# A change to a kernel

A Trainium2 kernel in Tile. Each change is traced through the code before it is run; then its result is given, and at the end why.

## The inputs

From the reference program:

~~~python
D_MODEL = 2048
BATCH = 1
SEQ = 256
DEPTH = 1
LRU_WIDTH = D_MODEL // 2
LRU_HEADS = 8
LRU_BLOCK = LRU_WIDTH // LRU_HEADS
LRU_CONV = 4
LRU_C = 8.0
N_HEADS = 8
N_KV_HEADS = 2
GQA = N_HEADS // N_KV_HEADS
HEAD_DIM = (D_MODEL - LRU_WIDTH) // N_HEADS
ATTN_WIDTH = N_HEADS * HEAD_DIM
KV_WIDTH = N_KV_HEADS * HEAD_DIM
MIX_WIDTH = LRU_WIDTH + ATTN_WIDTH
N_BRANCH = 3
CMP_BLOCK = 32
CMP_STRIDE = 16
SEL_BLOCK = 64
N_SEL = 16
N_LOCAL_SEL = 2
WINDOW = 512
Q_BLOCK = 128
IN_WIDTH = 2 * LRU_WIDTH + ATTN_WIDTH + 6 * KV_WIDTH + N_BRANCH * N_HEADS
D_FF = 3 * D_MODEL
FFN_CONV = 3
EPS = 1e-6
NEG_INF = -1e30
FORCE_SCORE = 1e4
kernel_name = 'hymba_rglru_nsa_convffn_block'
~~~

The reference program's inputs, by name, type and shape:

~~~text
x: float32 [1, 256, 2048]
g_mix: float32 [1, 2048]
w_in: float32 [1, 2048, 4632]
lru_conv_w: float32 [1, 4, 1024]
lru_conv_b: float32 [1, 1024]
lru_wa: float32 [1, 8, 128, 128]
lru_ba: float32 [1, 1024]
lru_wx: float32 [1, 8, 128, 128]
lru_bx: float32 [1, 1024]
lru_lambda: float32 [1, 1024]
cmp_pe_k: float32 [1, 32, 128]
cmp_w1_k: float32 [1, 4096, 128]
cmp_b1_k: float32 [1, 128]
cmp_w2_k: float32 [1, 128, 128]
cmp_pe_v: float32 [1, 32, 128]
cmp_w1_v: float32 [1, 4096, 128]
cmp_b1_v: float32 [1, 128]
cmp_w2_v: float32 [1, 128, 128]
g_lru_out: float32 [1, 1024]
g_attn_out: float32 [1, 1024]
w_out: float32 [1, 2048, 2048]
g_ffn: float32 [1, 2048]
w_up: float32 [1, 2048, 12288]
ffn_conv_w: float32 [1, 3, 6144]
ffn_conv_b: float32 [1, 6144]
w_down: float32 [1, 6144, 2048]
g_final: float32 [2048]
~~~

## The kernel

This version passes the check below.

~~~python
from collections import deque
from contextlib import ExitStack
import concourse.bass as bass
import concourse.tile as tile
from concourse import mybir
from concourse._compat import with_exitstack
from concourse.masks import make_causal_mask, make_identity
F32 = mybir.dt.float32
F32R = mybir.dt.float32r
AF = mybir.ActivationFunctionType
OP = mybir.AluOpType
AX = mybir.AxisListType
P = 128
S = 256
NB = S // P
D = 2048
KT = D // P
LRU = 1024
HEADS = 8
KVH = 2
GQA = HEADS // KVH
FF = 3 * D
NC = 15
CB = 32
CS = 16
EPS = 1e-6
NEG = -1e30
QSCALE = 128 ** -0.5
LOAD = 2048
PART = 1024
LOOK_LOAD = 5
LOOK_SPLIT = 2
FF_CUT = 3
TILE_NS = 655
TAIL = 8
C_X, C_G, C_Q, C_KC, C_VC, C_KS, C_VS, C_KW, C_VW, C_BG = (
    0, 1024, 2048, 3072, 3328, 3584, 3840, 4096, 4352, 4608)
class Part:
    def __init__(self, load, k0, nk, cols, mm, post):
        self.load, self.k0, self.nk, self.cols = load, k0, nk, cols
        self.mm, self.post, self.pre = mm, post, None
        self.hi = self.lo = None
class Lane:
    def __init__(self):
        self.tasks, self.due = deque(), 0
    def add(self, task):
        self.tasks.append(task)
    def run(self, now):
        while self.tasks and self.due <= now:
            try:
                self.due = max(self.due, now - TILE_NS) + next(self.tasks[0])
            except StopIteration:
                self.tasks.popleft()
    def drain(self):
        for t in self.tasks:
            for _ in t:
                pass
        self.tasks.clear()
@with_exitstack
def hymba_block(ctx, tc, x, g_mix, w_in, lru_conv_w, lru_conv_b, lru_wa, lru_ba, lru_wx, lru_bx, lru_lambda,
                cmp_pe_k, cmp_w1_k, cmp_b1_k, cmp_w2_k, cmp_pe_v, cmp_w1_v, cmp_b1_v, cmp_w2_v,
                g_lru_out, g_attn_out, w_out, g_ffn, w_up, ffn_conv_w, ffn_conv_b, w_down, g_final, out):
    nc = tc.nc
    PSUM = bass.MemoryType.PSUM
    pool = lambda name, bufs=1, **kw: ctx.enter_context(tc.tile_pool(name=name, bufs=bufs, **kw))
    cst = pool("cst")
    resp = pool("res")
    acts = pool("acts", 2 * KT // 4)
    rawp = pool("raw", 3)
    hip = pool("hi", 4)
    lop = pool("lo", 4)
    sm = pool("sm", 2)
    ev = pool("ev", 1)
    ps_mm = pool("ps_mm", 2, space=PSUM)
    ps_s = pool("ps_s", 2, space=PSUM)
    ps_t = pool("ps_t", 2, space=PSUM)
    mm = nc.tensor.matmul
    tt = nc.vector.tensor_tensor
    stt = nc.vector.scalar_tensor_tensor
    ts = nc.vector.tensor_scalar
    act = nc.scalar.activation
    ident = cst.tile([P, P], F32, name="ident")
    make_identity(nc, ident)
    xr = resp.tile([P, NB, D], F32, name="xr")
    x3 = x[0].rearrange("(b p) c -> p b c", p=P)
    def load_x(cg):
        nc.sync.dma_start(xr[:, :, cg * 512:(cg + 1) * 512], x3[:, :, cg * 512:(cg + 1) * 512])
    gm_row = cst.tile([KT, P], F32, name="gm_row")
    load_x(0)
    nc.scalar.dma_start(gm_row, g_mix[0].rearrange("(k p) -> k p", p=P))
    warm = rawp.tile([P, LOAD], F32, name="raw")[:, :256]
    nc.vector.memset(warm, 0.0)
    wps = ps_s.tile([P, 512], F32, name="s")
    for _ in range(6):
        mm(wps[:, :256], lhsT=warm[:, :P], rhs=warm, start=True, stop=True)
    mixctx, cmpctx = ExitStack(), ExitStack()
    mix = mixctx.enter_context(tc.tile_pool(name="mix", bufs=1))
    cmpp = cmpctx.enter_context(tc.tile_pool(name="cmpp", bufs=1))
    rows = cmpp.tile([98, P], F32, name="rows")
    frow = cmpp.tile([96, 2, P], F32, name="frow")
    perow = cmpp.tile([64, P], F32, name="perow")
    r128 = lambda v: v.rearrange("(k p) -> k p", p=P)
    def load_vectors():
        q = nc.gpsimd
        q.dma_start(perow[0:32], cmp_pe_k[0])
        q.dma_start(perow[32:64], cmp_pe_v[0])
        q.dma_start(rows[80:81], cmp_b1_k)
        q.dma_start(rows[81:82], cmp_b1_v)
        q.dma_start(rows[0:32], lru_conv_w[0].rearrange("t (k p) -> (t k) p", p=P))
        for r, v in ((32, lru_conv_b), (40, lru_ba), (48, lru_bx), (56, lru_lambda), (64, g_lru_out), (72, g_attn_out)):
            q.dma_start(rows[r:r + 8], r128(v[0]))
        q.dma_start(rows[82:98], r128(g_ffn[0]))
        q.dma_start(frow[:, 0], ffn_conv_w[0, 0:2].rearrange("t (k p) -> (t k) p", p=P))
        q.dma_start(frow[0:48, 1], r128(ffn_conv_w[0, 2]))
        q.dma_start(frow[48:96, 1], r128(ffn_conv_b[0]))
    load_vectors()
    ones = cst.tile([P, 1], F32, name="ones")
    nc.vector.memset(ones, 1.0)
    cmask = cst.tile([P, P], F32, name="cmask")
    make_causal_mask(nc, cmask, mask_val=NEG)
    cval = cst.tile([P, NB, NC], F32, name="cval")
    cneg = cst.tile([P, NB, NC], F32, name="cneg")
    nc.vector.memset(cval, 1.0)
    for b in range(NB):
        nc.gpsimd.affine_select(cval[:, b], cval[:, b], compare_op=OP.is_ge, fill=0.0, base=b * P - (CB - 1),
                                pattern=[[-CS, NC]], channel_multiplier=1)
    ts(cneg, cval, -1.0, -NEG, op0=OP.add, op1=OP.mult)
    gm = cst.tile([P, KT], F32, name="gm")
    vec = cst.tile([P, 98], F32, name="vec")
    fvec = cst.tile([P, 2, 96], F32, name="fvec")
    pe = cst.tile([P, 64], F32, name="pe")
    cols = lambda dst, src, n: (lambda t: (nc.tensor.transpose(t[:, :n], src, ident[:n, :n]),
                                           nc.vector.tensor_copy(dst, t[:, :n])))(ps_t.tile([P, 512], F32, name="pt"))
    cols(gm, gm_row, KT)
    conv_w = lambda tap, t: vec[:, tap * 8 + t:tap * 8 + t + 1]
    conv_b = lambda t: vec[:, 32 + t:33 + t]
    g_lru = lambda t: vec[:, 64 + t:65 + t]
    g_att = lambda t: vec[:, 72 + t:73 + t]
    g_ff = lambda t: vec[:, 82 + t:83 + t]
    f_w = lambda tap, t: fvec[:, tap // 2, (tap % 2) * 48 + t:(tap % 2) * 48 + t + 1]
    f_b = lambda t: fvec[:, 1, 48 + t:49 + t]
    def inv_sqrt(v, y):
        w = v.shape[-1]
        r = sm.tile([P, w], F32, name="rms_r")
        t = sm.tile([P, w], F32, name="rms_t")
        nc.vector.reciprocal(r, v)
        act(r, r, AF.Sqrt)
        if w == 1:
            stt(t, r, v, r, op0=OP.mult, op1=OP.mult)
        else:
            tt(t, r, r, op=OP.mult)
            tt(t, t, v, op=OP.mult)
        ts(t, t, -0.5, 1.5, op0=OP.mult, op1=OP.add)
        tt(y, r, t, op=OP.mult)
    def inv_rms(total, n, name):
        v = sm.tile(total.shape, F32, name="rms_v")
        y = cst.tile(total.shape, F32, name=name)
        ts(v, total, 1.0 / n, EPS, op0=OP.mult, op1=OP.add)
        inv_sqrt(v, y)
        return y
    def across(rs, name):
        t = ps_t.tile([P, 512], F32, name="pt")
        for b in range(NB):
            mm(t[:, b * P:(b + 1) * P], lhsT=rs[:, b:b + 1].to_broadcast([P, P]), rhs=ident, start=True, stop=True)
        r = cst.tile([P, S], F32, name=name)
        nc.vector.tensor_copy(r, t[:, :S])
        return r
    def over_pair(r):
        return r.unsqueeze(1).to_broadcast([P, 2, S])
    def split_new():
        return acts.tile([P, 4, 2, S], F32R, name="act")
    def scratch_new():
        return split_new().bitcast(F32)
    def two_parts(dst, src, gain=None):
        hi, lo = dst[:, 0], dst[:, 1]
        if gain is None:
            act(hi, src, AF.Copy)
            tt(lo, src, hi.bitcast(F32), op=OP.subtract)
        else:
            act(hi, src, AF.Copy, scale=gain)
            stt(lo, src, gain, hi.bitcast(F32), op0=OP.mult, op1=OP.subtract)
    def transpose_in(cg, g, dst):
        for pair in range(2):
            t = ps_t.tile([P, 512], F32, name="pt")
            for j in range(2):
                c = cg * 512 + (pair * 2 + j) * P
                for b in range(NB):
                    nc.tensor.transpose(t[:, j * S + b * P:j * S + (b + 1) * P], xr[:, b, c:c + P], ident)
            for j in range(2):
                i = pair * 2 + j
                two_parts(dst[:, i], t[:, j * S:(j + 1) * S], g(cg * 4 + i))
    junk = cst.tile([P, 512], mybir.dt.bfloat16, name="junk")
    def squares(dst, cg):
        for b in range(NB):
            act(junk, xr[:, b, cg * 512:(cg + 1) * 512], AF.Square, accum_out=dst[:, b, cg:cg + 1])
    parts = []
    lanes = {n: Lane() for n in ("x", "att", "lru", "gate")}
    def group(w, c0, ncols, kts, mm_fn, post, cuts=None, row0=0):
        part_k = PART // ncols
        load_k = LOAD // ncols // part_k * part_k
        cuts = cuts or [min(load_k, kts - k) for k in range(0, kts, load_k)]
        state, mine = {}, []
        for i, n in enumerate(cuts):
            k = sum(cuts[:i])
            src = w[row0 + k * P:row0 + (k + n) * P, c0:c0 + ncols].rearrange("(k p) c -> p k c", p=P)
            ld = {"src": src, "n": n, "cols": ncols, "k0": k, "tile": None, "room": None}
            for j in range(0, n, part_k):
                m = min(part_k, n - j)
                mine.append(Part(ld, k + j, m, ncols, (mm_fn, state, kts), post if k + j + m == kts else None))
        parts.extend(mine)
        return mine
    def emit_load(ld):
        size = ld["n"] * ld["cols"]
        room, at = ld["room"] or ({}, 0)
        t = room["t"] if at else rawp.tile([P, LOAD], F32, name="raw")
        room["t"] = t
        ld["tile"] = t[:, at:at + size].rearrange("p (k c) -> p k c", k=ld["n"])
        nc.sync.dma_start(ld["tile"], ld["src"])
    def emit_split(p):
        if p.pre:
            p.pre()
        i = p.k0 - p.load["k0"]
        src = p.load["tile"][:, i:i + p.nk].rearrange("p k c -> p (k c)")
        hi = hip.tile([P, PART], F32R, name="hi")
        lo = lop.tile([P, PART], F32R, name="lo")
        n = p.nk * p.cols
        act(hi[:, :n], src, AF.Copy)
        tt(lo[:, :n], src, hi[:, :n].bitcast(F32), op=OP.subtract)
        p.hi = hi[:, :n].rearrange("p (k c) -> p k c", k=p.nk)
        p.lo = lo[:, :n].rearrange("p (k c) -> p k c", k=p.nk)
    def run_stream():
        il = isp = 0
        now = 0
        for i, p in enumerate(parts):
            while il < len(parts) and il <= i + LOOK_LOAD:
                if parts[il].load["tile"] is None:
                    emit_load(parts[il].load)
                if il in on_load:
                    on_load[il]()
                il += 1
            while isp < len(parts) and isp <= i + (1 if i < 9 else LOOK_SPLIT if i < len(parts) - 9 else 3):
                emit_split(parts[isp])
                isp += 1
            fn, state, kts = p.mm
            for j in range(p.nk):
                fn(p, j, p.k0 + j, state, kts)
                now += TILE_NS * p.cols // 256
                if p.post and j == p.nk - 1:
                    p.post(state)
                for lane in lanes.values():
                    lane.run(now)
    on_load = {}
    def mm_weights_still(src):
        def fn(p, j, k, st, kts):
            if k == 0:
                st["ps"] = ps_mm.tile([P, 2, 512], F32, name="mm")
            a = src(k)
            last = k == kts - 1
            for m in range(2):
                o = st["ps"][:, m]
                wh, wl = p.hi[:, j, m * P:(m + 1) * P], p.lo[:, j, m * P:(m + 1) * P]
                both = lambda: mm(o, lhsT=wh, rhs=a.rearrange("p a s -> p (a s)"), start=k == 0, stop=last)
                if not last:
                    both()
                mm(o[:, S:], lhsT=wl, rhs=a[:, 0], start=False, stop=False)
                if last:
                    both()
        return fn
    def halves(dst, ps):
        t = ev.tile([P, 2, S], F32, name="ev")
        nc.scalar.copy(t, ps[:, :, S:])
        tt(dst, ps[:, :, :S], t, op=OP.add)
    def normed(a, rs):
        nc.gpsimd.tensor_tensor(a, a, over_pair(shared[rs]), op=OP.mult)
    def mm_weights_move(src):
        def fn(p, j, k, st, kts):
            if k == 0:
                st["ps"] = ps_mm.tile([P, 2, 512], F32, name="mm")
            for b in range(NB):
                moving(st["ps"][:, b, :p.cols], src(k), b, p, j, k, kts)
        return fn
    def moving(o, a, b, p, j, k, kts, keep=lambda ins: ins):
        h, l = a[:, 0, b * P:(b + 1) * P], a[:, 1, b * P:(b + 1) * P]
        keep(mm(o, lhsT=h, rhs=p.hi[:, j], start=k == 0, stop=False))
        mm(o, lhsT=h, rhs=p.lo[:, j], start=False, stop=False)
        mm(o, lhsT=l, rhs=p.hi[:, j], start=False, stop=k == kts - 1)
    xT = []
    xss = cst.tile([P, NB, 4], F32, name="xss")
    shared = {}
    def ready_x(cg):
        xT.append(split_new())
        transpose_in(cg, lambda k: gm[:, k:k + 1], xT[cg])
    def norm_x():
        for cg in range(4):
            squares(xss, cg)
            yield 2000
        cols(pe, perow, 64)
        cols(vec, rows, 98)
        cols(fvec[:, 0], frow[:, 0], 96)
        cols(fvec[:, 1], frow[:, 1], 96)
        tot = sm.tile([P, NB], F32, name="tot")
        nc.vector.tensor_reduce(tot, xss, axis=AX.X, op=OP.add)
        shared["rs"] = inv_rms(tot, D, "rs")
        yield 3000
        shared["rsb"] = across(shared["rs"], "rsb")
        rsq = cst.tile([P, S], F32, name="rsbq")
        nc.vector.tensor_scalar_mul(rsq, shared["rsb"], QSCALE)
        shared["rsbq"] = rsq
        rsh = cst.tile([P, NB], F32, name="rsh")
        nc.vector.tensor_scalar_mul(rsh, shared["rs"], 0.5)
        shared["rsh"] = rsh
        blocks(0)
        yield 1000
        blocks(1)
    tiles_of = lambda src: (lambda k: src[k // 4][:, k % 4])
    still_x, move_x = mm_weights_still(tiles_of(xT)), mm_weights_move(tiles_of(xT))
    kcat = mix.tile([P, KVH, 2, S], F32, name="kcat")
    vnat = [mix.tile([P, NB, 2, 256], F32R, name=f"vnat{i}") for i in range(2)]
    qT = mix.tile([P, HEADS, S], F32, name="qT")
    gates = mix.tile([P, NB, 24], F32, name="gates")
    kcmp = mix.tile([P, KVH * NC], F32, name="kcmp")
    vcmp = [mix.tile([NC, KVH, P], F32R, name=f"vcmp{i}") for i in range(2)]
    kvc = cmpp.tile([P, 2, KVH, S], F32, name="kvc")
    w2 = cmpp.tile([P, 2, P], F32, name="w2")
    kbs = [cmpp.tile([P, CB, 2, KVH * NC], F32R, name=f"kbs{i}") for i in range(2)]
    NST = 4 * KVH * NC
    def post_cmp_in(which):
        def post(st):
            halves(kvc[:, which], st["ps"])
        return post
    def blocks(which):
        nc.gpsimd.tensor_tensor(kvc[:, which], kvc[:, which], over_pair(shared["rsb"]), op=OP.mult)
        src = kvc[:, which].rearrange("p v (n l) -> p l v n", l=CS)
        kb = cmpp.tile([P, CB, KVH * NC], F32, name="kb")
        dst = kb.rearrange("p l (v n) -> p l v n", v=KVH)
        for half in range(2):
            for v in range(KVH):
                off = pe[:, which * CB + half * CS:which * CB + (half + 1) * CS]
                nc.gpsimd.tensor_tensor(dst[:, half * CS:(half + 1) * CS, v], src[:, :, v, half:half + NC],
                                        off.unsqueeze(2).to_broadcast([P, CS, NC]), op=OP.add)
        act(kbs[which][:, :, 0], kb, AF.Copy)
        tt(kbs[which][:, :, 1], kb, kbs[which][:, :, 0].bitcast(F32), op=OP.subtract)
    def mm_cmp(which):
        def fn(p, j, k, st, kts):
            if k % 2:
                return
            if k == 0:
                st["ps"] = ps_s.tile([P, 512], F32, name="s")
            o = st["ps"][:NST, :2 * P]
            w = kbs[which][:, k:k + 2].rearrange("p l a n -> p (l a n)")
            for m, src in enumerate((p.hi, p.lo)):
                mm(o, lhsT=w, rhs=src[:, j:j + 2].rearrange("p k c -> p (k c)"), start=k == 0 and m == 0,
                   stop=k == kts - 2 and m == 1)
        return fn
    def post_cmp(which):
        n = KVH * NC
        def post(st):
            lanes["x"].add(finish_cmp(st["ps"]))
        def finish_cmp(ps):
            ho = cmpp.tile([NST, 2 * P], F32, name="ho")
            nc.vector.tensor_copy(ho, ps[:NST, :2 * P])
            yield 2000
            t = ps_t.tile([P, 512], F32, name="pt")
            nc.tensor.transpose(t[:, :NST], ho[:, P:], ident[:NST, :NST])
            nc.tensor.transpose(t[:, :NST // 2], ho[:NST // 2, :P], ident[:NST // 2, :NST // 2])
            h = cmpp.tile([P, n], F32, name="h")
            nc.vector.tensor_reduce(h, t[:, :NST].rearrange("p (a n) -> p n a", a=4), axis=AX.X, op=OP.add)
            hT = cmpp.tile([P, n], F32, name="hT")
            act(hT, h, AF.Gelu_apprx_tanh, bias=vec[:, 80 + which:81 + which])
            yield 4000
            t = ps_t.tile([P, 512], F32, name="pt")
            if which == 0:
                mm(t[:, :n], lhsT=w2[:, 0], rhs=hT, start=True, stop=True)
                nc.vector.tensor_copy(kcmp, t[:, :n])
            else:
                for v in range(KVH):
                    o = t[:NC, v * P:(v + 1) * P]
                    mm(o, lhsT=hT[:, v * NC:(v + 1) * NC], rhs=w2[:, 1], start=True, stop=True)
                src = t[:NC, :KVH * P].rearrange("p (v d) -> p v d", v=KVH)
                act(vcmp[0], src, AF.Copy)
                tt(vcmp[1], src, vcmp[0].bitcast(F32), op=OP.subtract)
                cmpctx.close()
                open_mixers()
        return post
    def post_keys(br):
        def post(st):
            halves(kcat[:, :, br], st["ps"])
            normed(kcat[:, :, br], "rsb")
        return post
    def post_values(br):
        def post(st):
            for b in range(NB):
                src, rs = st["ps"][:, b, :256], shared["rs"][:, b:b + 1]
                act(vnat[0][:, b, br], src, AF.Copy, scale=rs)
                stt(vnat[1][:, b, br], src, rs, vnat[0][:, b, br].bitcast(F32), op0=OP.mult, op1=OP.subtract)
            if br == 1:
                for b in range(NB):
                    act(gates[:, b], st["ps"][:, b, 256:280], AF.Tanh, scale=shared["rsh"][:, b:b + 1])
                ts(gates, gates, 0.5, 0.5, op0=OP.mult, op1=OP.add)
        return post
    def post_q(i):
        def post(st):
            q = qT[:, 2 * i:2 * i + 2]
            halves(q, st["ps"])
            normed(q, "rsbq")
            if i % 2 == 1:
                yA.append(split_new())
                for b in range(NB):
                    lanes["att"].add(attention(i // 2, b))
        return post
    yA, yL = [], []
    att_sq = cst.tile([P, S], F32, name="att_sq")
    late = {}
    def open_mixers():
        late["at"] = mixctx.enter_context(tc.tile_pool(name="at", bufs=1))
        late["lr"] = mixctx.enter_context(tc.tile_pool(name="lr", bufs=1))
        lam = vec[:, 56:64]
        t = [sm.tile([P, 8], F32, name=f"sp{i}") for i in range(4)]
        sp = cst.tile([P, 8], F32, name="sp")
        stt(t[0], lam, -1.0, lam, op0=OP.mult, op1=OP.max)
        act(t[0], t[0], AF.Exp, scale=-1.0)
        ts(t[1], t[0], 2.0, None, op0=OP.add)
        nc.vector.reciprocal(t[1], t[1])
        tt(t[1], t[0], t[1], op=OP.mult)
        tt(t[2], t[1], t[1], op=OP.mult)
        ts(t[3], t[2], 1.0 / 17, None, op0=OP.mult)
        for n in (15, 13, 11, 9, 7, 5, 3):
            stt(t[3], t[3], 1.0 / n, t[2], op0=OP.add, op1=OP.mult)
        stt(t[3], t[3], 1.0, t[1], op0=OP.add, op1=OP.mult)
        ts(t[0], lam, -1.0, 0.0, op0=OP.mult, op1=OP.max)
        stt(sp, t[3], 2.0, t[0], op0=OP.mult, op1=OP.add)
        late["sp2"] = cst.tile([P, 8], F32, name="sp2")
        late["sp4n"] = cst.tile([P, 8], F32, name="sp4n")
        late["vh"] = cst.tile([P, 16], F32, name="vh")
        nc.vector.tensor_scalar_mul(late["sp2"], sp, 2.0)
        nc.vector.tensor_scalar_mul(late["sp4n"], sp, -4.0)
        nc.vector.tensor_scalar_mul(late["vh"], vec[:, 40:56], 0.5)
    def attention(g, b):
        at = late["at"]
        nk = b + 1
        qs = slice(b * P, (b + 1) * P)
        nm = sm.tile([P, GQA, 2], F32, name="nm")
        tot = sm.tile([P, GQA, 3], F32, name="at_tot")
        cf = sm.tile([P, GQA, 3], F32, name="cf")
        c = ps_s.tile([P, 512], F32, name="s")
        c4 = c[:, :GQA * 16].rearrange("p (h n) -> p h n", h=GQA)[:, :, :NC]
        for h in range(GQA):
            mm(c4[:, h], lhsT=qT[:, g * GQA + h, qs], rhs=kcmp[:, g * NC:(g + 1) * NC], start=True, stop=True)
        pc = at.tile([P, GQA, NC], F32, name="pc")
        cm = sm.tile([P, GQA], F32, name="cm")
        tt(pc, c4, cneg[:, b].unsqueeze(1).to_broadcast([P, GQA, NC]), op=OP.add)
        nc.vector.tensor_reduce(cm, pc, axis=AX.X, op=OP.max)
        tt(pc, pc, cm.unsqueeze(2).to_broadcast([P, GQA, NC]), op=OP.subtract)
        act(pc, pc, AF.Exp)
        nc.vector.tensor_reduce(tot[:, :, 0], pc, axis=AX.X, op=OP.add)
        tt(pc, pc, cval[:, b].unsqueeze(1).to_broadcast([P, GQA, NC]), op=OP.mult)
        yield 700
        w = nk * P
        hpb = 2 // nk
        pr = at.tile([P, GQA, 2, S], F32, name="pr")
        for h0 in range(0, GQA, hpb):
            s = ps_s.tile([P, 512], F32, name="s")
            s4 = s.rearrange("p (h r k) -> p h r k", h=hpb, r=2)
            for i in range(hpb):
                mm(s4[:, i], lhsT=qT[:, g * GQA + h0 + i, qs], rhs=kcat[:, g, :, :w], start=True, stop=True)
            diag = s4[:, :, :, w - P:].rearrange("p h r k -> p (h r) k")
            tt(diag, diag, cmask.unsqueeze(1).to_broadcast([P, hpb * 2, P]), op=OP.add)
            nc.vector.tensor_reduce(nm[:, h0:h0 + hpb], s4, axis=AX.X, op=OP.max, negate=True)
            for i in range(hpb):
                for r in range(2):
                    act(pr[:, h0 + i, r, :w], s4[:, i, r], AF.Exp, bias=nm[:, h0 + i, r:r + 1],
                        accum_out=tot[:, h0 + i, r + 1:r + 2])
            yield 1400
        yield 1000
        nc.vector.reciprocal(cf, tot)
        tt(cf, cf, gates[:, b, g * GQA * 3:(g + 1) * GQA * 3].rearrange("p (h r) -> p h r", r=3), op=OP.mult)
        tt(pc, pc, cf[:, :, 0:1].to_broadcast([P, GQA, NC]), op=OP.mult)
        for r in range(2):
            for h in range(GQA):
                ts(pr[:, h, r, :w], pr[:, h, r, :w], cf[:, h, r + 1:r + 2], None, op0=OP.mult)
            yield 1500
        o = ps_s.tile([P, 512], F32, name="s")
        steps = [(r, k) for r in range(2) for k in range(nk)] + [None]
        before = None
        def weigh(job, first, last):
            kp, p, v = job
            mm(o, lhsT=v[0], rhs=p[0][:kp], start=first, stop=False)
            mm(o, lhsT=v[0], rhs=p[1][:kp], start=False, stop=False)
            mm(o, lhsT=v[1], rhs=p[0][:kp], start=False, stop=last)
        for n, step in enumerate(steps):
            t = ps_t.tile([P, 512], F32, name="pt")
            kp = P if step else NC
            for h in range(GQA):
                src = pr[:, h, step[0], step[1] * P:(step[1] + 1) * P] if step else pc[:, h]
                nc.tensor.transpose(t[:kp, h * P:(h + 1) * P], src, ident)
            pT = [at.tile([P, 512], F32R, name=f"pT{n % 2}{i}") for i in range(2)]
            act(pT[0][:kp], t[:kp], AF.Copy)
            tt(pT[1][:kp], t[:kp], pT[0][:kp].bitcast(F32), op=OP.subtract)
            if before:
                weigh(before, n == 1, False)
            before = kp, pT, [v[:, step[1], step[0], g * P:(g + 1) * P] if step else c[:, g] for v, c in zip(vnat, vcmp)]
            yield 2000
        weigh(before, False, True)
        yield 900
        sq = at.tile([P, 512], F32R, name="pT00").bitcast(F32)
        act(sq, o, AF.Square)
        for h in range(GQA):
            two_parts(yA[g][:, h, :, qs], o[:, h * P:(h + 1) * P], g_att(g * GQA + h))
        nc.gpsimd.tensor_tensor(sq[:, :256], sq[:, :256], sq[:, 256:], op=OP.add)
        nc.gpsimd.tensor_tensor(sq[:, :P], sq[:, :P], sq[:, P:256], op=OP.add)
        if g == 0:
            nc.gpsimd.tensor_copy(att_sq[:, qs], sq[:, :P])
        else:
            nc.gpsimd.tensor_tensor(att_sq[:, qs], att_sq[:, qs], sq[:, :P], op=OP.add)
        yield 1500
        if g == 1 and b == NB - 1:
            yield 5000
            shared["rsA"] = channel_rms(att_sq, "rsA")
    def channel_rms(sq, name):
        t = ps_t.tile([P, 512], F32, name="pt")
        for b in range(NB):
            mm(t[:, b:b + 1], lhsT=sq[:, b * P:(b + 1) * P], rhs=ones, start=True, stop=True)
        tot = sm.tile([P, NB], F32, name="tot")
        nc.vector.tensor_copy(tot, t[:, :NB])
        return inv_rms(tot, LRU, name)
    lru_sq = cst.tile([P, S], F32, name="lru_sq")
    halfway = []
    gated = []
    def post_lru_x(i):
        def post(st):
            xp = late["lr"].tile([P, 2, S + 3], F32, name="xp")
            nc.gpsimd.memset(xp[:, :, 0:3], 0.0)
            halves(xp[:, :, 3:], st["ps"])
            normed(xp[:, :, 3:], "rsb")
            lanes["lru"].add(lru(i, xp))
        return post
    def lru(i, xp):
        lr = late["lr"]
        if i % 2 == 0:
            halfway.append(scratch_new())
        mine = halfway[i // 2][:, (i % 2) * 2:(i % 2) * 2 + 2]
        q, iu = mine[:, :, 0], mine[:, :, 1]
        u, r, e = (lr.tile([P, 2, S], F32, name=n) for n in ("u", "r", "e"))
        wg = lr.tile([P, 2, 2, P], F32, name="wg")
        nc.gpsimd.dma_start(wg[:, 0], lru_wa[0, 2 * i:2 * i + 2].rearrange("h p e -> p h e"))
        nc.gpsimd.dma_start(wg[:, 1], lru_wx[0, 2 * i:2 * i + 2].rearrange("h p e -> p h e"))
        for m in range(2):
            t = 2 * i + m
            nc.gpsimd.tensor_scalar(u[:, m], xp[:, m, 0:S], conv_w(0, t), conv_b(t), op0=OP.mult, op1=OP.add)
            for tap in range(1, 4):
                stt(u[:, m], xp[:, m, tap:tap + S], conv_w(tap, t), u[:, m], op0=OP.mult, op1=OP.add)
            yield 1500
        yield 700
        for m in range(2):
            t = 2 * i + m
            gp = ps_t.tile([P, 512], F32, name="pt")
            for j in range(2):
                mm(gp[:, j * S:(j + 1) * S], lhsT=wg[:, j, m], rhs=u[:, m], start=True, stop=True)
            act(r[:, m], gp[:, :S], AF.Tanh, scale=0.5, bias=late["vh"][:, t:t + 1])
            act(iu[:, m], gp[:, S:], AF.Tanh, scale=0.5, bias=late["vh"][:, 8 + t:9 + t])
            act(e[:, m], r[:, m], AF.Exp, scale=late["sp4n"][:, t:t + 1], bias=late["sp4n"][:, t:t + 1])
            act(r[:, m], r[:, m], AF.Tanh, scale=late["sp2"][:, t:t + 1], bias=late["sp2"][:, t:t + 1])
            yield 1300
        stt(q, e, 1.0, r, op0=OP.add, op1=OP.mult)
        stt(iu, iu, 1.0, u, op0=OP.add, op1=OP.mult)
        yield 1300
    def post_lru_g(i):
        def post(st):
            gt = late["lr"].tile([P, 2, S], F32, name=f"gt{i}")
            halves(gt, st["ps"])
            normed(gt, "rsb")
            gated.append(gt)
            if i == 3:
                lanes["lru"].add(recurrence())
        return post
    def recurrence():
        room = scratch_new()
        ms = [room[:, :, h] for h in range(2)]
        for m, w in zip(ms, halfway):
            stt(m, w[:, :, 0], 2.0, w[:, :, 0], op0=OP.subtract, op1=OP.mult)
            nc.gpsimd.tensor_scalar(w[:, :, 0], w[:, :, 0], -1.0, 1.0, op0=OP.mult, op1=OP.add)
        yield 2600
        for m in ms:
            act(m, m, AF.Sqrt, scale=-0.25)
        yield 1500
        for m, w in zip(ms, halfway):
            tt(w[:, :, 1], w[:, :, 1], m, op=OP.mult)
            yield 1500
            for j in range(4):
                nc.vector.tensor_tensor_scan(m[:, j], w[:, j, 0], w[:, j, 1], 0.0, op0=OP.mult, op1=OP.add)
            yield 2000
        for gt in gated:
            act(gt, gt, AF.Gelu_apprx_tanh)
        yield 2000
        for i, gt in enumerate(gated):
            tt(gt, gt, ms[i // 2][:, (i % 2) * 2:(i % 2) * 2 + 2], op=OP.mult)
            if i % 2 == 0:
                yL.append(split_new())
            for m in range(2):
                two_parts(yL[i // 2][:, (i % 2) * 2 + m], gt[:, m], g_lru(2 * i + m))
            yield 1500
            for m in range(2):
                if i == 0 and m == 0:
                    nc.gpsimd.tensor_tensor(lru_sq, gt[:, 0], gt[:, 0], op=OP.mult)
                else:
                    nc.gpsimd.tensor_tensor(gt[:, m], gt[:, m], gt[:, m], op=OP.mult)
                    nc.gpsimd.tensor_tensor(lru_sq, lru_sq, gt[:, m], op=OP.add)
            yield 1000
        yield 5000
        shared["rsL"] = channel_rms(lru_sq, "rsL")
    hT = []
    hss = cst.tile([P, NB, 4], F32, name="hss")
    def post_out(kind, cg):
        def post(st):
            if cg == 0 and kind == 1:
                for lane in lanes.values():
                    lane.drain()
                mixctx.close()
            sl = slice(cg * 512, (cg + 1) * 512)
            for b in range(NB):
                stt(xr[:, b, sl], st["ps"][:, b], shared["rsL" if kind else "rsA"][:, b:b + 1], xr[:, b, sl], op0=OP.mult, op1=OP.add)
            if kind == 1:
                hT.append(split_new())
                transpose_in(cg, g_ff, hT[cg])
                squares(hss, cg)
                if cg == 3:
                    tot = sm.tile([P, NB], F32, name="tot")
                    nc.vector.tensor_reduce(tot, hss, axis=AX.X, op=OP.add)
                    shared["rsb2"] = across(inv_rms(tot, D, "rs2"), "rsb2")
                    late["ff"] = ctx.enter_context(tc.tile_pool(name="ff", bufs=2))
                    late["gf"] = pool("tail").tile([P, D], F32, name="gf")
                    nc.gpsimd.dma_start(late["gf"], bass.AP(tensor=g_final.tensor, offset=g_final.offset, ap=[[0, P], [1, D]]))
        return post
    FT = FF // P // FF_CUT
    aT = []
    fss = cst.tile([P, NB, 4], F32, name="fss")
    def post_up_u(t0):
        def post(st):
            ff = late["ff"]
            up = ff.tile([P, 2, S + 2], F32, name="up")
            cv = ff.tile([P, 2, S], F32, name="cv")
            nc.gpsimd.memset(up[:, :, 0:2], 0.0)
            halves(up[:, :, 2:], st["ps"])
            normed(up[:, :, 2:], "rsb2")
            for m in range(2):
                t = t0 + m
                ts(cv[:, m], up[:, m, 0:S], f_w(0, t), None, op0=OP.mult)
                stt(cv[:, m], up[:, m, 1:1 + S], f_w(1, t), cv[:, m], op0=OP.mult, op1=OP.add)
                stt(cv[:, m], up[:, m, 2:2 + S], f_w(2, t), cv[:, m], op0=OP.mult, op1=OP.add)
                act(cv[:, m], cv[:, m], AF.Gelu_apprx_tanh, bias=f_b(t))
            normed(cv, "rsb2")
            late["cv"] = cv
        return post
    def post_up_v(t0):
        def post(st):
            cv = late["cv"]
            i = t0 % FT
            if i % 4 == 0:
                aT.append(split_new())
            v = late["ff"].tile([P, 2, S], F32, name="v")
            halves(v, st["ps"])
            tt(v, v, cv, op=OP.mult)
            two_parts(aT[t0 // 4][:, i % 4:i % 4 + 2].rearrange("p k a s -> p a k s"), v)
        return post
    def post_down(piece, cg):
        sl = slice(cg * 512, (cg + 1) * 512)
        def post(st):
            tt(xr[:, :, sl], st["ps"], xr[:, :, sl], op=OP.add)
            if piece == FF_CUT - 1:
                squares(fss, cg)
                for b in range(NB):
                    nc.gpsimd.tensor_tensor(xr[:, b, sl], xr[:, b, sl], late["gf"][:, sl], op=OP.mult)
                if cg == 2:
                    nc.vector.tensor_reduce(fpre, fss[:, :, :3], axis=AX.X, op=OP.add)
                    ts(fpre, fpre, 1.0 / D, EPS, op0=OP.mult, op1=OP.add)
                    act(junk[:, 0:1], ones, AF.Sqrt)
        return post
    fpre = cst.tile([P, NB], F32, name="fpre")
    def mm_tail(p, j, k, st, kts):
        if k == 0:
            st["ps"] = [ps_s.tile([P, 512], F32, name="s") for _ in range(NB)]
            st["rest"] = []
        rest = k >= kts - TAIL
        def one(b, p, j, k):
            moving(st["ps"][b], last_act(k), b, p, j, k, kts, tc.keep_in_program_order)
        one(0, p, j, k)
        if rest:
            st["rest"].append((p, j, k))
        else:
            one(1, p, j, k)
        if k == kts - 1:
            finish(0, st)
            for q in st["rest"]:
                one(1, *q)
            finish(1, st)
    def finish(b, st):
        sl = slice(3 * 512, 4 * 512)
        h = xr[:, b, sl]
        v = sm.tile([P, 1], F32, name="fin_v")
        rs = sm.tile([P, 1], F32, name="fin_rs")
        tt(h, st["ps"][b], h, op=OP.add)
        act(junk, h, AF.Square, accum_out=fss[:, b, 3:4])
        ts(v, fss[:, b, 3:4], 1.0 / D, fpre[:, b:b + 1], op0=OP.mult, op1=OP.add)
        inv_sqrt(v, rs)
        o3 = out[0].rearrange("(b p) c -> p b c", p=P)
        act(xr[:, b, 0:512], xr[:, b, 0:512], AF.Copy, scale=rs)
        nc.vector.tensor_scalar_mul(xr[:, b, 512:1024], xr[:, b, 512:1024], rs)
        nc.sync.dma_start(o3[:, b, 0:1024], xr[:, b, 0:1024])
        act(xr[:, b, 1024:1536], xr[:, b, 1024:1536], AF.Copy, scale=rs)
        stt(h, h, rs, late["gf"][:, sl], op0=OP.mult, op1=OP.mult)
        nc.scalar.dma_start(o3[:, b, 1024:], xr[:, b, 1024:])
    wi, wo, wu, wd = w_in[0], w_out[0], w_up[0], w_down[0]
    def by_turns(a, b):
        n = len(parts) - len(a) - len(b)
        parts[n:] = [p for pair in zip(a, b) for p in pair]
    gk = group(wi, C_KC, 256, KT, still_x, post_cmp_in(0), cuts=[2, 2, 4, 4, 4])
    gv = group(wi, C_VC, 256, KT, still_x, post_cmp_in(1), cuts=[4, 4, 4, 4])
    by_turns(gk[1:], gv)
    for cg in range(4):
        gk[cg + (cg > 0)].pre = lambda cg=cg: ready_x(cg)
    at = 0
    for p in parts:
        at = at if at % LOAD else 0
        if not at:
            room = {}
        p.load["room"] = (room, at)
        at += p.nk * p.cols
    group(wi, C_KS, 256, KT, still_x, post_keys(0))
    by_turns(group(wi, C_KW, 256, KT, still_x, post_keys(1)),
             group(cmp_w1_k[0], 0, P, CB, mm_cmp(0), post_cmp(0)))
    by_turns(group(wi, C_VS, 256, KT, move_x, post_values(0)),
             group(cmp_w1_v[0], 0, P, CB, mm_cmp(1), post_cmp(1)))
    group(wi, C_VW, 280, KT, move_x, post_values(1))
    for i in range(4):
        group(wi, C_Q + i * 256, 256, KT, still_x, post_q(i))
    for i in range(4):
        group(wi, C_X + i * 256, 256, KT, still_x, post_lru_x(i))
    for i in range(4):
        group(wi, C_G + i * 256, 256, KT, still_x, post_lru_g(i))
    for kind, src, row0 in ((0, yA, LRU), (1, yL, 0)):
        for cg in range(4):
            group(wo, cg * 512, 512, LRU // P, mm_weights_move(tiles_of(src)), post_out(kind, cg), row0=row0)
    still_h = mm_weights_still(tiles_of(hT))
    for piece in range(FF_CUT):
        for t0 in range(piece * FT, (piece + 1) * FT, 2):
            group(wu, t0 * P, 256, KT, still_h, post_up_u(t0))
            group(wu, FF + t0 * P, 256, KT, still_h, post_up_v(t0))
        last_act = lambda k, base=piece * FT // 4: aT[base + k // 4][:, k % 4]
        for cg in range(4):
            end = piece == FF_CUT - 1 and cg == 3
            group(wd, cg * 512, 512, FT, mm_tail if end else mm_weights_move(last_act),
                  None if end else post_down(piece, cg), row0=piece * FT * P)
    for cg in range(1, 4):
        on_load[2 * cg] = lambda cg=cg: load_x(cg)
    on_load[0] = lambda: lanes["x"].add(norm_x())
    lanes["x"].due = 6 * 4 * TILE_NS
    w2_load = lambda: [nc.gpsimd.dma_start(w2[:, i], w[0]) for i, w in enumerate((cmp_w2_k, cmp_w2_v))]
    on_load[9] = w2_load
    run_stream()
_INS = ['x', 'g_mix', 'w_in', 'lru_conv_w', 'lru_conv_b', 'lru_wa', 'lru_ba', 'lru_wx', 'lru_bx', 'lru_lambda',
        'cmp_pe_k', 'cmp_w1_k', 'cmp_b1_k', 'cmp_w2_k', 'cmp_pe_v', 'cmp_w1_v', 'cmp_b1_v', 'cmp_w2_v',
        'g_lru_out', 'g_attn_out', 'w_out', 'g_ffn', 'w_up', 'ffn_conv_w', 'ffn_conv_b', 'w_down', 'g_final']
_OUTS = [((1, S, D), 'float32')]
def kernel(**inputs):
    import numpy as _np
    import concourse.bacc as _bacc
    from concourse.bass_utils import run_bass_kernel_spmd as _run
    nc = _bacc.Bacc("TRN2", target_bir_lowering=False, num_devices=1)
    arrays, args = {}, []
    for name in _INS:
        a = _np.ascontiguousarray(inputs[name])
        arrays[f"in_{name}_dram"] = a
        args.append(nc.dram_tensor(f"in_{name}_dram", a.shape, mybir.dt.from_np(a.dtype), kind="ExternalInput").ap())
    for i, (shape, dtype) in enumerate(_OUTS):
        args.append(nc.dram_tensor(f"out_{i}_dram", shape, mybir.dt.from_np(_np.dtype(dtype)), kind="ExternalOutput").ap())
    with tile.TileContext(nc, schedule_with_timeline_sim=True) as tc:
        hymba_block(tc, *args)
    r = _run(nc, [arrays], core_ids=[0])
    return r.results[0]["out_0_dram"]
~~~

## The check

Each version is built for the chip and then run in the instruction-level simulator with its race detector on. The run must end, and the outputs must be finite and agree with the reference within bounds. A version can fail by a data race, a semaphore race, a deadlock, NaN or inf, wrong values, a read of memory that it has not written, or a refusal by the build. The simulator fills memory that was never written with NaN and refuses most reads of bytes that still belong to an earlier tile. Tile gives a tile its slot at its first write; tiles of one tag take their slots in the order in which the code first writes them, while other ready work may be reordered; a deadlock over slots is found when the kernel is built.

## Change 1, to the kernel above

~~~diff
--- before.py
+++ after.py
@@ -250,6 +250,18 @@
                 for lane in lanes.values():
                     lane.run(now)
     on_load = {}
+    def mm_weights_still_plain(src):
+        def fn(p, j, k, st, kts):
+            if k == 0:
+                st["ps"] = ps_mm.tile([P, 2, 512], F32, name="mm")
+            a = src(k)
+            for m in range(2):
+                o = st["ps"][:, m, :S]
+                wh, wl = p.hi[:, j, m * P:(m + 1) * P], p.lo[:, j, m * P:(m + 1) * P]
+                mm(o, lhsT=wh, rhs=a[:, 0], start=k == 0, stop=False)
+                mm(o, lhsT=wh, rhs=a[:, 1], start=False, stop=False)
+                mm(o, lhsT=wl, rhs=a[:, 0], start=False, stop=k == kts - 1)
+        return fn
     def mm_weights_still(src):
         def fn(p, j, k, st, kts):
             if k == 0:
@@ -313,7 +325,7 @@
         yield 1000
         blocks(1)
     tiles_of = lambda src: (lambda k: src[k // 4][:, k % 4])
-    still_x, move_x = mm_weights_still(tiles_of(xT)), mm_weights_move(tiles_of(xT))
+    still_x, move_x = mm_weights_still_plain(tiles_of(xT)), mm_weights_move(tiles_of(xT))
     kcat = mix.tile([P, KVH, 2, S], F32, name="kcat")
     vnat = [mix.tile([P, NB, 2, 256], F32R, name=f"vnat{i}") for i in range(2)]
     qT = mix.tile([P, HEADS, S], F32, name="qT")
@@ -326,7 +338,7 @@
     NST = 4 * KVH * NC
     def post_cmp_in(which):
         def post(st):
-            halves(kvc[:, which], st["ps"])
+            nc.vector.tensor_copy(kvc[:, which], st["ps"][:, :, :S])
         return post
     def blocks(which):
         nc.gpsimd.tensor_tensor(kvc[:, which], kvc[:, which], over_pair(shared["rsb"]), op=OP.mult)
@@ -384,11 +396,12 @@
         return post
     def post_keys(br):
         def post(st):
-            halves(kcat[:, :, br], st["ps"])
-            normed(kcat[:, :, br], "rsb")
-        return post
+            tt(kcat[:, :, br], st["ps"][:, :, :S], over_pair(shared["rsb"]), op=OP.mult)
+        return post
+    ready = set()
     def post_values(br):
         def post(st):
+            ready.add(br)
             for b in range(NB):
                 src, rs = st["ps"][:, b, :256], shared["rs"][:, b:b + 1]
                 act(vnat[0][:, b, br], src, AF.Copy, scale=rs)
@@ -400,9 +413,7 @@
         return post
     def post_q(i):
         def post(st):
-            q = qT[:, 2 * i:2 * i + 2]
-            halves(q, st["ps"])
-            normed(q, "rsbq")
+            tt(qT[:, 2 * i:2 * i + 2], st["ps"][:, :, :S], over_pair(shared["rsbq"]), op=OP.mult)
             if i % 2 == 1:
                 yA.append(split_new())
                 for b in range(NB):
@@ -436,6 +447,8 @@
         nc.vector.tensor_scalar_mul(late["sp4n"], sp, -4.0)
         nc.vector.tensor_scalar_mul(late["vh"], vec[:, 40:56], 0.5)
     def attention(g, b):
+        while "at" not in late:
+            yield TILE_NS
         at = late["at"]
         nk = b + 1
         qs = slice(b * P, (b + 1) * P)
@@ -477,8 +490,10 @@
         tt(pc, pc, cf[:, :, 0:1].to_broadcast([P, GQA, NC]), op=OP.mult)
         for r in range(2):
             for h in range(GQA):
-                ts(pr[:, h, r, :w], pr[:, h, r, :w], cf[:, h, r + 1:r + 2], None, op0=OP.mult)
+                (nc.gpsimd.tensor_scalar if r else ts)(pr[:, h, r, :w], pr[:, h, r, :w], cf[:, h, r + 1:r + 2], None, op0=OP.mult)
             yield 1500
+        while len(ready) < 2:
+            yield TILE_NS
         o = ps_s.tile([P, 512], F32, name="s")
         steps = [(r, k) for r in range(2) for k in range(nk)] + [None]
         before = None
@@ -530,8 +545,7 @@
         def post(st):
             xp = late["lr"].tile([P, 2, S + 3], F32, name="xp")
             nc.gpsimd.memset(xp[:, :, 0:3], 0.0)
-            halves(xp[:, :, 3:], st["ps"])
-            normed(xp[:, :, 3:], "rsb")
+            tt(xp[:, :, 3:], st["ps"][:, :, :S], over_pair(shared["rsb"]), op=OP.mult)
             lanes["lru"].add(lru(i, xp))
         return post
     def lru(i, xp):
@@ -567,8 +581,7 @@
     def post_lru_g(i):
         def post(st):
             gt = late["lr"].tile([P, 2, S], F32, name=f"gt{i}")
-            halves(gt, st["ps"])
-            normed(gt, "rsb")
+            tt(gt, st["ps"][:, :, :S], over_pair(shared["rsb"]), op=OP.mult)
             gated.append(gt)
             if i == 3:
                 lanes["lru"].add(recurrence())
@@ -728,11 +741,13 @@
     group(wi, C_KS, 256, KT, still_x, post_keys(0))
     by_turns(group(wi, C_KW, 256, KT, still_x, post_keys(1)),
              group(cmp_w1_k[0], 0, P, CB, mm_cmp(0), post_cmp(0)))
-    by_turns(group(wi, C_VS, 256, KT, move_x, post_values(0)),
-             group(cmp_w1_v[0], 0, P, CB, mm_cmp(1), post_cmp(1)))
+    still_q = lambda i: group(wi, C_Q + i * 256, 256, KT, still_x, post_q(i))
+    by_turns(still_q(0), group(cmp_w1_v[0], 0, P, CB, mm_cmp(1), post_cmp(1)))
     group(wi, C_VW, 280, KT, move_x, post_values(1))
-    for i in range(4):
-        group(wi, C_Q + i * 256, 256, KT, still_x, post_q(i))
+    still_q(1)
+    group(wi, C_VS, 256, KT, move_x, post_values(0))
+    still_q(2)
+    still_q(3)
     for i in range(4):
         group(wi, C_X + i * 256, 256, KT, still_x, post_lru_x(i))
     for i in range(4):
~~~

### Trace

1. The diff, hunk by hunk.
- `mm_weights_still_plain`: three matmuls per `m` into `st["ps"][:, m, :S]`, tag `mm` of `ps_mm`.
- `still_x` now uses it; `still_h` keeps the old function.
- `post_cmp_in`: one `tensor_copy` from PSUM to `kvc`.
- `post_keys`: one multiply from PSUM by `rsb` into `kcat`.
- `ready` set, filled in `post_values`.
- `post_q`: one multiply by `rsbq` into `qT`.
- `attention`: a loop until `"at"` is in `late`; scaling of `pr` for r = 1 on GpSimd; a loop until `ready` holds two.
- `post_lru_x` and `post_lru_g`: one multiply each, into `xp` and `gt`.
- Group order: q0 interleaved with the v compression, then VW, q1, VS, q2, q3.

2. Does the plain function accumulate correctly? The tile is [P, 2, 512] F32, so `m` = 0 fills bank 0 of the tile and `m` = 1 bank 1, 2048 bytes each. At k = 0 the first matmul of each `m` has `start=True`; the Trainium skill's PSUM page says that clears the bits of the whole bank on the quadrants written, and the two groups lie in different banks, so neither clears the other. k = 7 has three adds; k = 15 ends with `stop=k == kts - 1` on the third. The terms are hi·hi, hi·lo and lo·hi, the same three that the old halves summed. Columns 256 to 511 are never written, so every reader must stay below `S`.

3. Which readers take the tiles of `still_x`? The users are KC, KV, KS, KW, q0 to q3, X and G. Their posts are `post_cmp_in`, `post_keys`, `post_q`, `post_lru_x` and `post_lru_g`, and each now reads `st["ps"][:, :, :S]`. `halves`, which reads `ps[:, :, S:]`, remains only in `post_up_u` and `post_up_v`, fed by `still_h`, the old function. No reader of the unwritten half is left.

4. Operands of the new VectorE ops. Each `tt` has one PSUM input and one SBUF input, `over_pair` giving [P, 2, S] with a zero step; the limit of one PSUM tensor input is kept. Outputs are F32 SBUF of shape [P, 2, S]: `kcat[:, :, br]`, `qT[:, 2i:2i+2]`, `xp[:, :, 3:]` of width 256, `gt`. `kvc[:, which]` is [P, KVH, S], also 2 by 256. All match.

5. Is `shared["rsb"]` set when `post_keys(0)` is traced? `norm_x` starts at 15720, yields four times 2000, then 3000, so `rsb` exists near 26.7 µs of `now`. KC and KV take 32 tiles and KS 16, so `post_keys(0)` comes at 48 × 655 = 31.4 µs. `rsbq` and `rsh` are made in the same resumption as `rsb`, and `post_q(0)` is later still. `blocks(0)` at 26.7 µs follows both copies into `kvc`, whose groups end by 32 × 655 = 21 µs. Closed by these numbers.

6. The interleaving. `still_q(0)` gives cols 256, `part_k` 4, so 4 parts; the compression group gives cols 128, `part_k` 8, kts 32, so 4 parts. `zip` drops none, and arguments are evaluated before `by_turns` computes `n`. The open PSUM tiles are one `mm` and one `s`, with two slots each. Load sizes stay at 2048 elements, so `raw` is used as by VS before.

7. Could attention for group 0 start before its inputs exist? `post_q(1)` adds it after the compression, VW and q1. `open_mixers()` runs at the end of `finish_cmp` for `which` = 1, after `vcmp` is written, and lane x runs that task after `which` = 0, which wrote `kcmp`. So `"at" in late` implies both. `gates` is written by `post_values(1)`, before q1. `kcat` is complete after KW. `qT[0:4]` comes from q0 and q1, both traced.

8. Does `vnat[:, :, 0]` exist before `weigh`? VS now follows q1. The generator reaches `while len(ready) < 2` after 700 + 2·1400 + 1000 + 2·1500 = 7.5 µs for b = 0, while VS takes 16 × 655 = 10.5 µs. So the loop does spin a few tiles, then `post_values(0)` adds 0 and emits its writes right after `ready.add(br)` in the same call, before `lane.run` resumes. `o` is taken only after the loop, so no `s` slot is held meanwhile.

9. Can a waiting loop hang Python? In `Lane.run`, `due = max(due, now - TILE_NS) + next(...)`. With a yield of 655, `due` becomes at least `now`; at equality one more pass gives `now + 655`, and the loop exits. In `drain`, lane x comes before att, and all VS and VW posts are done by then. Both loops end.

10. Is attention finished before `wo` needs `yA` and `rsA`? Group 0 costs about 15.9 + 22.7 = 38.6 µs plus some 3 µs of waiting, starting 48 tiles (31.4 µs) before q3 ends. About 10 µs carry over, then 38.6 plus 5, near 54 µs, against 128 tiles of X and G, 83.8 µs. `yA[1]` and `rsA` exist in time.

11. Slots of `act`: 8. The order is xT (4), yA0, yA1, halfway0, halfway1, then `room` as ninth, which waits for xT0. `recurrence` is added after G's last reads of xT are traced. The order of requests is unchanged, so no cycle appears. `xp` with one slot: `lru(i)` reads it within its first two steps, against 10.5 µs per X group.

12. GpSimd `tensor_scalar` on `pr[:, h, 1, :w]`: SBUF in and out, scalar `cf` [P, 1] in SBUF, no PSUM, the form already used in `lru`. Each core treats its own partitions, and Tile orders it after the Exp and before the transposes that read `pr`. In-place elementwise is harmless.

13. SBUF: no tile or pool is added, and the `ev` tag remains for the feed-forward. `cmpctx.close()` still comes after the last use of `w2`, `ho` and `hT` in `finish_cmp`, and q0's tiles live in `mix`, outside that pool.

14. No fault has been found. The riskiest new access is the read of `vnat` for r = 0 in `weigh`, since VS moved behind q1; `while len(ready) < 2` closes it. Next is `late["at"]`, closed by `while "at" not in late`. The forecast is that the version passes.

Verdict before the run: it passes the check (chance of passing: 92 in 100).

### Result

The version passed the check.

## Why change 1 passed

A near version read memory that it had not written, or went out of bounds:

~~~text
RuntimeError: Attempt to read data for sbuf tensor vnat0_153 (id: 24) accessed memory that's uninitialized
~~~

From that version to this one:

~~~diff
--- before.py
+++ after.py
@@ -399,6 +399,8 @@
             tt(kcat[:, :, br], st["ps"][:, :, :S], over_pair(shared["rsb"]), op=OP.mult)
         return post
+    ready = set()
     def post_values(br):
         def post(st):
+            ready.add(br)
             for b in range(NB):
                 src, rs = st["ps"][:, b, :256], shared["rs"][:, b:b + 1]
@@ -446,4 +448,6 @@
         nc.vector.tensor_scalar_mul(late["vh"], vec[:, 40:56], 0.5)
     def attention(g, b):
+        while "at" not in late:
+            yield TILE_NS
         at = late["at"]
         nk = b + 1
@@ -489,4 +493,6 @@
                 (nc.gpsimd.tensor_scalar if r else ts)(pr[:, h, r, :w], pr[:, h, r, :w], cf[:, h, r + 1:r + 2], None, op0=OP.mult)
             yield 1500
+        while len(ready) < 2:
+            yield TILE_NS
         o = ps_s.tile([P, 512], F32, name="s")
         steps = [(r, k) for r in range(2) for k in range(nk)] + [None]
~~~

The place most easily broken is the move of `group(wi, C_VS, 256, KT, move_x, post_values(0))` behind `still_q(1)`. `post_q(1)` starts `attention(0, 0)`, so that task runs on its lane while VS is still being traced.

Its first weighted step is `(0, 0)`, which reads `vnat[0][:, 0, 0]`. Only `post_values(0)` writes this, 16 × 655 = 10480 ns after q1. With `Lane.run`'s credit of up to `TILE_NS`, the generator resumes after its last scaling yield at 7205 ns. Without a wait, the first transpose falls there and the first `weigh` at tile 14, 9170 ns, before the write is traced. This is the near version, and its message names `vnat0` as uninitialized. Tile orders a read after writes traced earlier, so no semaphore could cover it.

`while len(ready) < 2` together with `ready.add(br)` holds the generator until `post_values(0)` runs; its writes are emitted in that same call, before `lane.run`.

The rule comes from the code (trace order is program order) and the message. The plain accumulation holds because the two `m` groups lie in different banks and every post fed by `still_x` reads only `:S`.

On a chip. No chip run of this version is shown, and a pass in the simulator leaves that open.

The trace in hindsight. The forecast was right, and step 8 decided it: the generator reaches the loop before VS is finished, and the loop holds it.

Step 8 is false in one figure: "after 700 + 2·1400 + 1000 + 2·1500 = 7.5 µs". The yields sum to 7500 ns, but `max(self.due, now - TILE_NS)` credits the first of them with 655, so the loop is reached at tile 11, 7205 ns. The conclusion stands, with 5 tiles left before `post_values(0)`.

The remaining counts hold on recounting: a due time of 26720 (served at tile 41, 26855) against 31440 ns in step 5, 15900 + 22700 ns and 83840 ns in step 10, eight `act` tiles before `room` in step 11. Step 11 lists the `act` tiles in the order of the `split_new()` calls, which is not the slot order, since a slot is given at the first write. `halfway[0]` is first written by `lru(0)` about 45 µs after q1, before `yA[1]`, which `attention(1, 0)` first writes at about 56 µs; `room` is ninth either way. The pass shows that the build found no deadlock over slots.

To carry over. When a projection is moved behind the post that starts a generator reading its result, add up the generator's yields against the moved group's tiles, and look for a condition, not elapsed time, that holds the generator until the write has been traced.
